# A change to a kernel

A Trainium2 kernel in raw Bass. Each change is traced through the code before it is run; then its result is given, and at the end why.

## The inputs

From the reference program:

~~~python
D_MODEL = 1024
BATCH = 1
SEQ = 1024
DEPTH = 1
CHUNK = 64
PLE_DIM = 256
EPS = 1e-6
A_HEADS = 8
A_HEAD_DIM = 64
A_WIDTH = A_HEADS * A_HEAD_DIM
A_LOOKBACK = 8
A_BAND = A_LOOKBACK + 1
REL_CLIP = 128
N_REL = 2 * REL_CLIP + 1
B_HEADS = 4
B_KEY_DIM = 128
B_VAL_DIM = 128
B_QK_WIDTH = B_HEADS * B_KEY_DIM
B_V_WIDTH = B_HEADS * B_VAL_DIM
CONV_WIDTH = 4
B_CONV_CH = 2 * B_QK_WIDTH + B_V_WIDTH
D_FF = ((8 * D_MODEL // 3 + 255) // 256) * 256
N_BRANCH = 2
SPLIT_A = 3 * A_WIDTH
SPLIT_CONV = SPLIT_A + B_CONV_CH
SPLIT_Z = SPLIT_CONV + B_V_WIDTH
SPLIT_BETA = SPLIT_Z + B_HEADS
SPLIT_DECAY = SPLIT_BETA + B_HEADS
D_IN = SPLIT_DECAY + N_BRANCH * D_MODEL
kernel_name = "hybrid_chunked_attn_gated_deltanet_block"
_drawn_inputs = setup_inputs
def setup_inputs(seed: int = 0) -> dict:
    key = jax.random.key(seed)
    ks = jax.random.split(key, 24)
    f32 = jnp.float32
    def nrm(k, shape, scale):
        return jax.random.normal(k, shape, f32) * scale
    def gain(k, shape):
        return 1.0 + 0.1 * jax.random.normal(k, shape, f32)
    x = jax.random.normal(ks[0], (BATCH, SEQ, D_MODEL), f32)
    p = jax.random.normal(ks[1], (DEPTH, BATCH, SEQ, PLE_DIM), f32)
    g_mix = gain(ks[2], (DEPTH, D_MODEL))
    w_in = nrm(ks[3], (DEPTH, D_MODEL, D_IN), D_MODEL ** -0.5)
    conv_w = nrm(ks[4], (DEPTH, CONV_WIDTH, B_CONV_CH), CONV_WIDTH ** -0.5)
    a_log = jnp.log(jax.random.uniform(ks[5], (DEPTH, B_HEADS), f32, 1.0, 16.0))
    dt = jnp.exp(jax.random.uniform(ks[6], (DEPTH, B_HEADS), f32,
                                    np.log(1e-3), np.log(1e-1)))
    dt_bias = dt + jnp.log(-jnp.expm1(-dt))
    rel_bias = nrm(ks[7], (DEPTH, A_HEADS, N_REL), 0.1)
    w_onorm = gain(ks[8], (DEPTH, B_VAL_DIM))
    w_branch_a = nrm(ks[9], (DEPTH, A_WIDTH, D_MODEL), A_WIDTH ** -0.5)
    w_branch_b = nrm(ks[10], (DEPTH, B_V_WIDTH, D_MODEL), B_V_WIDTH ** -0.5)
    w_out = nrm(ks[11], (DEPTH, D_MODEL, D_MODEL), D_MODEL ** -0.5)
    g_ffn = gain(ks[12], (DEPTH, D_MODEL))
    w_gate_up = nrm(ks[13], (DEPTH, D_MODEL, 2 * D_FF), D_MODEL ** -0.5)
    w_down = nrm(ks[14], (DEPTH, D_FF, D_MODEL), D_FF ** -0.5)
    g_ple = gain(ks[15], (DEPTH, D_MODEL))
    w_ple_gate = nrm(ks[16], (DEPTH, D_MODEL, D_MODEL), D_MODEL ** -0.5)
    w_ple_proj = nrm(ks[17], (DEPTH, PLE_DIM, D_MODEL), PLE_DIM ** -0.5)
    g_final = gain(ks[18], (D_MODEL,))
    return {"x": x, "p": p, "g_mix": g_mix, "w_in": w_in, "conv_w": conv_w,
            "a_log": a_log, "dt_bias": dt_bias, "rel_bias": rel_bias, "w_onorm": w_onorm,
            "w_branch_a": w_branch_a, "w_branch_b": w_branch_b, "w_out": w_out,
            "g_ffn": g_ffn, "w_gate_up": w_gate_up, "w_down": w_down,
            "g_ple": g_ple, "w_ple_gate": w_ple_gate, "w_ple_proj": w_ple_proj,
            "g_final": g_final}
def setup_inputs(seed=0):
    import zlib
    import numpy as np
    out = dict(_drawn_inputs(seed))
    spreads = {}
    factors = {'rel_bias': 8.0, 'g_ple': 3.601}
    for name, (base, spread) in spreads.items():
        noise = np.random.default_rng([zlib.crc32(name.encode()), seed]).standard_normal(out[name].shape)
        drawn = base * np.exp(spread * noise) if base else spread * noise
        out[name] = __import__('jax').numpy.asarray(drawn.astype(out[name].dtype))
    for name, factor in factors.items():
        out[name] = (out[name] * factor).astype(out[name].dtype)
    return out
~~~

## The kernel

This version passes the check below. Parts that the changes do not touch are left out, as marked.

~~~python
import numpy as np
import concourse.bass as bass
from concourse import mybir
from contextlib import ExitStack
S, D, P = 1024, 1024, 128
KT = D // P
HALF = 512
TOK_TILES = S // P
CHUNK = 64
A_HEADS, A_DIM, LOOKBACK, REL_CLIP = 8, 64, 8, 128
PAIRS = A_HEADS // 2
WINDOW = 5 * P
B_HEADS, B_DIM = 4, 128
CONV = 4
D_FF = 2816
GROUPS = D_FF // (2 * P)
EPS = 1e-6
NEG = -1e30
C_IDENT, C_ONES, C_CUM, C_CHUNK, C_MASK, C_LEVEL = 0, 128, 256, 384, 512, 640
LEVELS = (1, 2, 4, 8, 16, 32)
C_EPS = C_LEVEL + 128 * len(LEVELS)
C_QKS = C_EPS + 1
N_CONST = C_QKS + 12
P_GMIX, P_GFFN, P_GPLE, P_GFIN, P_CONV = 0, 8, 16, 24, 32
P_ONORM = P_CONV + 12 * CONV
P_ALOG, P_DTB = P_ONORM + 1, P_ONORM + 5
N_PARAM = P_ONORM + 9
BLK_A, BLK_G, BLK_M = 13, 29, 45
BLK_O = BLK_M + 8
BLK_F = BLK_O + 8
BLK_PP = BLK_F + 6 * GROUPS
BLK_PG = BLK_PP + 2
N_BLK = BLK_PG + 8
JOB_A, JOB_G, JOB_M = BLK_A, BLK_G, BLK_M
JOB_O = JOB_M + 2 * 8
FILL_B = (1, 2, 1) + (2, 2) * 5 + (2, 2, 2, 2)
FILL_A = (4, 4, 3, 3, 3, 3, 3, 3, 3, 3, 2, 2, 2, 2, 2, 2, 1, 1, 2)
JOB_F = JOB_O + 8
JOB_T = JOB_F + 4 + 12 * (GROUPS - 1)
JOB_P = JOB_T + 8
def ffn_jobs(i):
    if isinstance(i, int) and i == 0:
        return [JOB_F + c for c in range(4)], []
    base = JOB_F + 4 + (i - 1) * 12
    return [base + 3 * c for c in range(4)], [base + 3 * (n // 2) + 1 + n % 2 for n in range(8)]
def cuts(counts):
    ends = [sum(counts[:n + 1]) for n in range(len(counts))]
    return list(zip([0] + ends, ends))
def hybrid_block(nc, x_t, p_t, blocks, consts_d, params_d, bias_d, out_t, spill):
    f32, f32r = mybir.dt.float32, mybir.dt.float32r
    ALU, ACT, AX = mybir.AluOpType, mybir.ActivationFunctionType, mybir.AxisListType
    ds = bass.ds
    ctx = ExitStack()
    with ctx:
        BASE = 16512
        K = 1024
        def at(name, shape, dt, offset):
            return nc.alloc_sbuf_tensor_at(name, shape, dt, offset=BASE + offset)
        def sem(name):
            return ctx.enter_context(nc.semaphore(name))
# ... lines 61 to 86 left out
        def tiny(name, n, dt=f32):
            off[0] += 32
            return at(name, [P, n], dt, off[0] - 32)
# ... lines 90 to 104 left out
        def four(name):
            return at(name, [P, 4, P], f32, next(spot))
        (kn, vn, gb, gamb, dtmp, decT, pT_, aT, qg, gk, kdec, vtok, T, TT, Ns, nwk, w_, state) = (
            four(n) for n in "kn vn gb gamb dtmp decT pT aT qg gk kdec vtok T TT Ns nwk w state".split())
# ... lines 109 to 113 left out
        g_log = at("g_log", [P, 32], f32, 203 * K + 128)
        neg_gc = at("neg_gc", [P, 32], f32, 203 * K + 256)
        gam = at("gam", [P, 32], f32, 203 * K + 384)
        kds = at("kds", [P, 32], f32, 203 * K + 512)
        gdiff = at("gdiff", [P, 32], f32, 203 * K + 640)
        bd_rows = at("bd_rows", [8, S], f32, 195 * K)
        stage = [at(f"stage{n}", [P, S], f32, 195 * K + 4 * K * n) for n in range(2)]
        osq = [at(f"osq{n}", [P, S], f32, 64 * K + 4 * K * n) for n in range(2)]
        oln = [at(f"oln{n}", [P, S], f32, (72, 84)[n] * K) for n in range(2)]
# ... lines 123 to 137 left out
        ones = consts[:, C_ONES:C_ONES + P]
        cum = consts[:, C_CUM:C_CUM + P]
        chunk_ones = consts[:, C_CHUNK:C_CHUNK + P]
        decay_mask = consts[:, C_MASK:C_MASK + P]
        level = [consts[:, C_LEVEL + P * n:C_LEVEL + P * (n + 1)] for n in range(len(LEVELS))]
        eps_col = consts[:, C_EPS:C_EPS + 1]
        def heads(a):
            return a.unsqueeze(1).to_broadcast([P, 4, P])
        acc = [ctx.enter_context(nc.psum_tensor(f"acc{n}", [P, HALF], f32)) for n in range(2)]
        pair_a = ctx.enter_context(nc.psum_tensor("pair_a", [P, 1024], f32))
        pair_b = ctx.enter_context(nc.psum_tensor("pair_b", [P, 1024], f32))
        one = [ctx.enter_context(nc.psum_tensor(f"one{n}", [P, HALF], f32)) for n in range(2)]
        def bank(n):
            t = (pair_a, pair_a, pair_b, pair_b, one[0], one[1])[n]
            c = (0, HALF, 0, HALF, 0, 0)[n]
            return t[:, c:c + HALF]
        def bank4(n):
            return bank(n).rearrange("p (h i) -> p h i", h=4)
        def sems(names):
            return [sem(n) for n in names.split()]
        smalls_loaded, hi_made, lo_made, acc_ready = sems("smalls_loaded hi_made lo_made acc_ready")
# ... lines 159 to 164 left out
        conv_done, silu_done, l2_sq, l2_sum, l2_ln, l2_inv, l2_done = sems(
            "conv_done silu_done l2_sq l2_sum l2_ln l2_inv l2_done")
        bd_ready, bd_scaled, bd_ln, neg_a_made, g_made, gc_ready, gc_read, gc_made = sems(
            "bd_ready bd_scaled bd_ln neg_a_made g_made gc_ready gc_read gc_made")
        (tiles_in, gb_made, gcb_ready, kk_ready, tok_ready, gamb_made, dtmp_made, dec_made, aT_made, vtok_made,
         keys_made, tt0_made, t0_ready, t0_made, aoff_made, n_ready, n_made, tn_ready, t_updated, wk_ready, nwk_made,
         wv_ready, w_made, o_ready, ds_ready, state_made, o_made, state_init) = sems(
            "tiles_in gb_made gcb_ready kk_ready tok_ready gamb_made dtmp_made dec_made aT_made vtok_made "
            "keys_made tt0_made t0_ready t0_made aoff_made n_ready n_made tn_ready t_updated wk_ready nwk_made "
            "wv_ready w_made o_ready ds_ready state_made o_made state_init")
        bias_loaded = sems("bias_loaded0 bias_loaded1")
        spilled = [sem(f"spilled{s}") for s in range(2)]
        gates_loaded = [sem(f"gates_loaded{s}") for s in range(2)]
# ... lines 178 to 187 left out
        class Num:
            def __init__(self, reg, step, base):
                self.reg, self.step, self.base = reg, step, base
            def __add__(self, n):
                return Num(self.reg, self.step, self.base + n)
            @property
            def parity(self):
                return self.base % 2
            @property
            def value(self):
                return self.base if self.reg is None else self.reg * self.step + self.base
            @property
            def turn(self):
                return self.base // 2 if self.reg is None else self.reg * (self.step // 2) + self.base // 2
        def num(n):
            return Num(None, 0, n)
        def lin(reg, step, base):
            return base if reg is None else reg * step + base
        def flat(t):
            return t[:, :, :].rearrange("p a b -> p (a b)")
        def half_of(h):
            return slice(h * HALF, (h + 1) * HALF)
        def settle(eng):
            eng.wait_ge(smalls_loaded, 32)
        def split_hi(act, n, dst, free):
            act.wait_ge(raw_loaded[n.parity], (n.turn + 1) * 16)
            if free is not None:
                act.wait_ge(acc_ready, free)
            nc.scalar.activation(dst, raw[n.parity][:, :], ACT.Copy).then_inc(hi_made, 1)
        def split_lo(pool, n, dst, hi):
            pool.wait_ge(hi_made, (n + 1).value)
            nc.gpsimd.tensor_tensor(dst, raw[n.parity][:, :], hi.bitcast(f32), ALU.subtract).then_inc(lo_made, 1)
        def fetch_hi(act, n, free):
            split_hi(act, n, flat(w_hi[n.parity]), free)
        def fetch_lo(pool, n):
            split_lo(pool, n, flat(w_lo[n.parity]), flat(w_hi[n.parity]))
        def fetch_down_hi(act, n, g, free):
            for r in range(2):
                split_hi(act, n + r, dw_hi[g][:, r, :], free)
        def fetch_down_lo(pool, n, g):
            for r in range(2):
                split_lo(pool, n + r, dw_lo[g][:, r, :], dw_hi[g][:, r, :])
        def project(pe, job, w, src, ks, block_no=None, source_wait=None, between=None):
            if block_no is not None:
                pe.wait_ge(lo_made, (block_no + 1).value)
            for half in range(2):
                if not (isinstance(job, int) and job == 0):
                    pe.wait_ge(acc_read[half], job)
                for n, (kw, kx) in enumerate(ks):
                    if source_wait is not None and half == 0:
                        source_wait(n)
                    for a, b in ((0, 0), (0, 1), (1, 0)):
                        last = nc.tensor.matmul(acc[half][:, :], w[a](kw), src[b][:, kx, half_of(half)],
                                                start=(n == 0 and a == b), stop=(n == len(ks) - 1 and a == 1))
                last.then_inc(acc_ready, 1)
                if half == 0 and between is not None:
                    between()
        def fill(pe, jobs, cut):
            for s in range(*cut):
                n, half, k = jobs[s // 16], s % 16 // 8, s % 8
                if s % 16 == 0:
                    pe.wait_ge(lo_made, (n + 1).value)
                if k == 0:
                    pe.wait_ge(acc_read[half], n.value)
                for a, b in ((w_hi, h_hi), (w_hi, h_lo), (w_lo, h_hi)):
                    last = nc.tensor.matmul(acc[half][:, :], a[n.parity][:, k, :], b[:, k, half_of(half)],
                                            start=(k == 0 and b is h_hi and a is w_hi), stop=(k == 7 and a is w_lo))
                if k == 7:
                    last.then_inc(acc_ready, 1)
        def spills(jobs):
            return jobs * 16 + 16
        def stage_out(dve, n, half):
            dve.wait_ge(spilled[n.parity], spills((n + -JOB_A).turn))
            job_done(dve, n.value, half)
            nc.vector.tensor_tensor(stage[n.parity][:, half_of(half)], acc[half][:, :], rstd[:, half_of(half)],
                                    ALU.mult).then_inc(acc_read[half], 1)
        def ring(n):
            return (lambda k: w_hi[n.parity][:, k, :]), (lambda k: w_lo[n.parity][:, k, :])
        def down_w(g, j):
            return (lambda r: dw_hi[g][:, r, j * P:(j + 1) * P]), (lambda r: dw_lo[g][:, r, j * P:(j + 1) * P])
        ALL = [(k, k) for k in range(8)]
        hx, h2x, mgx = (h_hi, h_lo), (h2_hi, h2_lo), (mg_hi, mg_lo)
        def job_done(eng, job, half):
            eng.wait_ge(acc_ready, job * 2 + (half + 1))
        def evacuated(eng, job, half):
            eng.wait_ge(acc_read[half], job + 1)
        def stat_sum(pe, ss):
            for half in range(2):
                last = nc.tensor.matmul(pair_a[:, half_of(half)], ones, ss[:, half_of(half)], start=True, stop=True)
            last.then_inc(stat_ready, 1)
        def stat_rstd(act, n, scratch):
            act.wait_ge(stat_ready, n)
            nc.scalar.activation(scratch[:, :], pair_a[:, :], ACT.Ln, bias=eps_col, scale=1.0 / D)
            act.drain()
            nc.scalar.activation(rstd[:, :], scratch[:, :], ACT.Exp, scale=-0.5).then_inc(rstd_ready, 1)
        def residual_hi(act, job, j, half, gcol, count):
            act.wait_ge(acc_read[half], job + 1)
            nc.scalar.activation(h2_hi[:, j, half_of(half)], x_sb[:, j, half_of(half)], ACT.Copy,
                                 scale=params[:, gcol + j:gcol + j + 1]).then_inc(norm_hi, 1)
            squares(act, j, half, count)
        def squares(act, j, half, count):
            c = count + 2 * j + half
            if c >= 2:
                act.wait_ge(sq_added, c - 1)
            nc.scalar.activation(tmp[half][:, :], x_sb[:, j, half_of(half)], ACT.Square).then_inc(sq_made, 1)
        def residual_lo(dve, j, half, gcol, count):
            dve.wait_ge(norm_hi, count + 2 * j + half + 1)
            nc.vector.scalar_tensor_tensor(h2_lo[:, j, half_of(half)], x_sb[:, j, half_of(half)],
                                           params[:, gcol + j:gcol + j + 1],
                                           h2_hi[:, j, half_of(half)].bitcast(f32), ALU.mult, ALU.subtract
                                           ).then_inc(norm_lo, 1)
        def add_squares(pool, j, half, count):
            c = count + 2 * j + half
            pool.wait_ge(sq_made, c + 1)
            if j == 0:
                nc.gpsimd.tensor_copy(sumsq2[:, half_of(half)], tmp[half][:, :]).then_inc(sq_added, 1)
            else:
                pool.wait_ge(sq_added, c - 1)
                nc.gpsimd.tensor_tensor(sumsq2[:, half_of(half)], sumsq2[:, half_of(half)], tmp[half][:, :],
                                        ALU.add).then_inc(sq_added, 1)
        fill_b, fill_a = cuts(FILL_B), cuts(FILL_A)
        FETCH_STEP = [max(0, [e > 16 * c for s, e in fill_a].index(True)) for c in range(3)]
        HALF_STEP = [[e >= 8 * (h + 1) for s, e in fill_a].index(True) for h in range(6)]
        HALF_PLACE = [[e >= 8 * (h + 1) for s, e in fill_b].index(True) for h in range(4)]
        block = ctx.enter_context(nc.Block())
        @block.sync
        def _(sp):
# ... lines 315 to 318 left out
            def load(i, s):
                sp.wait_ge(lo_made, i * 2 + (s - 1))
                src = blocks[ds(i * 2 + s, 1)].rearrange("a p n -> (a p) n")
                sp.dma_start(raw[s][:, :], src).then_inc(raw_loaded[s], 16)
            def store(n):
                for half in range(2):
                    sp.wait_ge(acc_read[half], (n + 1).value)
                dst = spill[ds((n + -JOB_A).value, 1)].rearrange("a p n -> (a p) n")
                sp.dma_start(dst, stage[n.parity][:, :]).then_inc(spilled[n.parity], 16)
# ... lines 328 to 345 left out
        def _(pool):
# ... lines 347 to 353 left out
            with pool.Fori(0, TOK_TILES) as t:
                n = Num(t, 2, BLK_A + 1)
                pool.wait_ge(aT_made, t + 1)
                for m in range(5):
                    g.tensor_tensor(aoff[m][:, :, :], aT[:, :, :], heads(level[m + 1]), ALU.mult
# ... lines 359 to 361 left out
            def load(dst, row, ready):
                settle(pool)
                src = spill[row] if isinstance(row, int) else spill[ds(row, 1)].rearrange("a p n -> (a p) n")
                pool.dma_start(dst[:, :], src).then_inc(ready, 16)
            for s in range(2):
                pool.wait_ge(spilled[s], spills(8))
            pool.wait_ge(o_made, 8)
            pool.wait_ge(state_made, 16)
            def load_bias(p):
                if p >= 2:
                    pool.wait_ge(sc_read, 16 * (p - 1))
                for hh in range(2):
                    pool.dma_start(biast[p % 2][hh][:, :], bias_d[2 * p + hh]).then_inc(bias_loaded[p % 2], 16)
# ... lines 375 to 397 left out
            def merge(i, ahead):
                for q in range(2):
                    fetch_lo(pool, Num(i, 2, BLK_M + q + 1))
                    if ahead:
                        pool.wait_ge(acc_read[1], i * 4 + (JOB_M + 2 * q + 2))
                        for c in range(2):
                            load(gate_sb[q][c], i * 4 + (20 + 2 * q + c), gates_loaded[q])
# ... lines 405 to 408 left out
            for j in range(8):
                fetch_lo(pool, num(BLK_O + j + 1))
                for half in range(2):
                    add_squares(pool, j, half, 0)
            def group(i, reg, gpar, step, last=False):
                n = Num(reg, 6 * step, BLK_F + 6 * i)
                for c in range(4):
# ... lines 416 to 445 left out
        def _(act):
            A = nc.scalar.activation
# ... lines 448 to 461 left out
            stat_rstd(act, 1, lnb)
            A(neg_a[:, :], params[:, P_ALOG:P_ALOG + 4], ACT.Exp).then_inc(neg_a_made, 1)
            def l2_inverse(n):
                idx = n.value
                act.wait_ge(l2_sum, idx + 1)
                A(lnb[:, :], (pair_a, pair_b)[n.parity][:, :], ACT.Ln, bias=eps_col).then_inc(l2_ln, 1)
                act.drain()
                if not (isinstance(idx, int) and idx == 0):
                    act.wait_ge(l2_done, idx)
                A(inv_l2[:, :], lnb[:, :], ACT.Exp, scale=-0.5).then_inc(l2_inv, 1)
            def conv_step(n, sq_job, inverse_prev):
                j = n.value
                fetch_hi(act, n + 2, j * 2 + 2)
                if inverse_prev:
                    l2_inverse(n + -7)
                act.wait_ge(conv_done, j)
                settle(act)
                A(mixb[:, (n + -1).value, :], conv[n.parity][:, :], ACT.Silu).then_inc(silu_done, 1)
                if sq_job:
                    act.drain()
                    A(sqv[(n + -5).parity][:, :], mixb[:, (n + -1).value, :], ACT.Square).then_inc(l2_sq, 1)
            fetch_hi(act, num(2), 2)
            for j in range(1, 6):
# ... lines 485 to 498 left out
            act.wait_ge(gc_made, 1)
            A(kds[:, :], gdiff[:, :], ACT.Exp).then_inc(gc_read, 1)
            A(sqv[1][:, :], mixb[:, 5, :], ACT.Square).then_inc(l2_sq, 1)
            with act.Fori(3, 6) as i:
# ... lines 503 to 505 left out
            l2_inverse(num(6))
            act.drain()
            l2_inverse(num(7))
            act.wait_ge(l2_done, 8)
            with act.Fori(0, TOK_TILES) as t:
                tok, n = ds(t * P, P), Num(t, 2, BLK_A + 1)
                settle(act)
                A(kn[:, :, :], mixb[:, 4:8, tok], ACT.Copy).then_inc(tiles_in, 1)
                A(vn[:, :, :], mixb[:, 0:4, tok], ACT.Copy).then_inc(tiles_in, 1)
                act.wait_ge(gcb_ready, t + 1)
                A(gamb[:, :, :], bank4(0), ACT.Exp).then_inc(gamb_made, 1)
                act.wait_ge(dtmp_made, t + 1)
                settle(act)
                for h in range(4):
                    last = A(decT[:, h, :], dtmp[:, h, :], ACT.Exp, bias=neg_gc[:, ds(t * 4 + h, 1)])
                last.then_inc(dec_made, 1)
                act.wait_ge(tok_ready, t + 1)
                A(vtok[:, :, :], bank4(4), ACT.Copy).then_inc(vtok_made, 1)
                fetch_hi(act, n + 1, n.value * 2)
                act.wait_ge(t0_ready, t + 1)
                A(T[:, :, :], bank4(5), ACT.Copy).then_inc(t0_made, 1)
                for m in range(5):
                    act.wait_ge(n_ready, t * 5 + (m + 1))
                    A(Ns[:, :, :], bank4(0), ACT.Copy).then_inc(n_made, 1)
                act.wait_ge(wk_ready, t + 1)
                A(nwk[:, :, :], bank4(3), ACT.Copy, scale=-1.0).then_inc(nwk_made, 1)
                fetch_hi(act, n + 2, n.value * 2 + 2)
                act.wait_ge(o_ready, t + 1)
                settle(act)
                A(mixb[:, 8:12, tok], bank4(5), ACT.Copy).then_inc(o_made, 1)
            act.wait_ge(state_made, 16)
            act.drain()
            for c in (0, 2):
                for d in (0, 1):
# ... lines 540 to 546 left out
                for d in (0, 1):
                    if c:
                        act.wait_ge(o_normed, d + 1)
                    A(oinv[d][:, :], oln[d][:, :], ACT.Exp, scale=-0.5).then_inc(o_inv, 1)
                act.drain()
                fetch_hi(act, num(BLK_G + 2 + c // 2), 2 * (JOB_G + 1 + c // 2))
# ... lines 553 to 594 left out
            def sigmoids(q, count):
                act.wait_ge(gates_loaded[q], count)
                for c in range(2):
                    A(gate_sb[q][c][:, :], gate_sb[q][c][:, :], ACT.Sigmoid).then_inc(gate_sig, 1)
            def merge(i, q, ahead=True):
                n, j = Num(None if isinstance(i, int) else i, 2, BLK_M + q + (2 * i if isinstance(i, int) else 0)), i * 2 + q
                fetch_hi(act, n + 1, i * 8 + (2 * JOB_M + 4 * q))
                if ahead:
                    sigmoids(1 - q, i * 32 + (32 + 32 * q))
                act.wait_ge(merged_made, j + 1)
                settle(act)
                A(mg_hi[:, j, :], prod[0][:, :], ACT.Copy).then_inc(mg_h, 1)
# ... lines 607 to 677 left out
        def _(dve):
            V = nc.vector
# ... lines 680 to 693 left out
            def l2_scale(idx, job):
                dve.wait_ge(l2_inv, idx + 1)
                STT(mixb[:, job, :], mixb[:, job, :], consts[:, ds(C_QKS + job, 1)] if not isinstance(job, int)
                    else consts[:, C_QKS + job:C_QKS + job + 1], inv_l2[:, :], ALU.mult, ALU.mult).then_inc(l2_done, 1)
            def conv_step(n, scale_prev):
# ... lines 699 to 704 left out
                for w in range(CONV):
# ... lines 706 to 708 left out
                    if w == 0:
                        if not (isinstance(j, int) and j < 3):
                            dve.wait_ge(silu_done, (n + -2).value)
                        last = TS(conv[n.parity][:, :], convin[:, 0:S], tap, None, ALU.mult)
                    else:
# ... lines 714 to 722 left out
            for j in range(1, 7):
# ... lines 724 to 738 left out
                if j == 3:
# ... lines 740 to 744 left out
                    dve.wait_ge(neg_a_made, 1)
                    STT(g4, g4, -1.0, neg_a[:, :].unsqueeze(1).to_broadcast([P, 8, 4]), ALU.mult, ALU.mult).then_inc(g_made, 1)
            for s in range(2):
                V.memset(stage[s][:, 0:1], 0.0).then_inc(spilled[s], 16)
# ... lines 749 to 757 left out
                stage_out(dve, num(JOB_A), half)
            l2_scale(6, 10)
            l2_scale(7, 11)
            V.memset(state[:, :, :], 0.0).then_inc(state_init, 1)
            dve.wait_ge(gc_read, 2)
            with dve.Fori(0, TOK_TILES) as t:
                tok = ds(t * P, P)
                jobs = [Num(t, 2, JOB_A + 1 + c) for c in range(2)]
                def stage_ended(*places):
                    for h in range(4):
                        if HALF_PLACE[h] in places:
                            stage_out(dve, jobs[h // 2], h % 2)
                def column(a):
                    return a[:, ds(t * 4, 4)].unsqueeze(2).to_broadcast([P, 4, P])
                TTs(gb[:, :, :], heads(ones), column(g_log), ALU.mult).then_inc(gb_made, 1)
                dve.wait_ge(gcb_ready, t + 1)
                dve.wait_ge(gamb_made, t + 1)
                TTs(dtmp[:, :, :], bank4(0), heads(decay_mask), ALU.add).then_inc(dtmp_made, 1)
                TTs(qg[:, :, :], mixb[:, 8:12, tok], gamb[:, :, :], ALU.mult)
                dve.wait_ge(dec_made, t + 1)
                dve.wait_ge(kk_ready, t + 1)
                for h in range(4):
                    last = STT(aT[:, h, :], decT[:, h, :], beta[:, ds(t * 4 + h, 1)], bank4(1)[:, h, :],
                               ALU.mult, ALU.mult)
                last.then_inc(aT_made, 1)
                dve.drain()
                TTs(TT[:, :, :], aT[:, :, :], heads(level[0]), ALU.mult)
                dve.drain()
                TTs(TT[:, :, :], heads(ident), TT[:, :, :], ALU.subtract).then_inc(tt0_made, 1)
                TTs(pT_[:, :, :], bank4(2), decT[:, :, :], ALU.mult)
                dve.wait_ge(tok_ready, t + 1)
                TTs(gk[:, :, :], bank4(3), column(gam), ALU.mult)
                TTs(kdec[:, :, :], bank4(3), column(kds), ALU.mult).then_inc(keys_made, 1)
                stage_ended(0, 1, 2)
                dve.wait_ge(t0_made, t + 1)
                for n in range(5):
                    dve.wait_ge(tn_ready, t * 5 + (n + 1))
                    if n < 4:
                        TTs(T[:, :, :], T[:, :, :], bank4(1), ALU.subtract)
                    TTs(TT[:, :, :], TT[:, :, :], bank4(2), ALU.subtract).then_inc(t_updated, 1)
                    stage_ended(3 + 2 * n, 4 + 2 * n)
                stage_ended(13)
                for c in range(2):
                    r = slice(c * CHUNK, (c + 1) * CHUNK)
                    dve.wait_ge(wv_ready, t * 2 + (c + 1))
                    TTs(w_[r, :, :], bank4(4)[r, :, :],
                        beta[r, ds(t * 4, 4)].unsqueeze(2).to_broadcast([CHUNK, 4, P]), ALU.mult).then_inc(w_made, 1)
                    dve.wait_ge(ds_ready, t * 2 + (c + 1))
                    end = (c + 1) * CHUNK - 1
                    for h in range(4):
                        last = STT(state[:, h, :], state[:, h, :], gamb[:, h, end:end + 1], bank4(0)[:, h, :],
                                   ALU.mult, ALU.add)
                    last.then_inc(state_made, 1)
                    stage_ended(*((14, 15), (16,))[c])
            for c in range(4):
                if c in (0, 2):
                    stage_out(dve, num(JOB_G + 1), c // 2)
                dve.wait_ge(o_inv, c + 1)
# ... lines 816 to 820 left out
            with dve.Fori(0, 2) as i:
                for q in range(2):
                    p = i * 2 + q
                    dve.wait_ge(bias_loaded[q], i * 32 + 32)
                    for u in range(19):
                        b, base = u % 2, p * 16
                        if u < 16:
# ... lines 828 to 831 left out
                            STT(sc[b][:, :width], pair_a[:, :width], A_DIM ** -0.5,
                                biast[q][u % 2][:, WINDOW - width:], ALU.mult, ALU.add).then_inc(sc_read, 1)
                            dve.drain()
                            V.tensor_reduce(nmax[:, b:b + 1], sc[b][:, :width], AX.X, ALU.max, negate=True
# ... lines 836 to 854 left out
            def gated(c):
                dve.wait_ge(z_silu, c + 1)
                TTs(mixb[:, 8 + c, :], mixb[:, 8 + c, :], z_sb[c][:, :], ALU.mult).then_inc(yb_made, 1)
            def gated_lo(c):
                dve.wait_ge(yb_h, c + 1)
                TTs(yb_lo[:, c, :], mixb[:, 8 + c, :], yb_hi[:, c, :].bitcast(f32), ALU.subtract).then_inc(yb_l, 1)
# ... lines 861 to 886 left out
            def residual(job, j, half):
                job_done(dve, job, half)
                TTs(x_sb[:, j, half_of(half)], x_sb[:, j, half_of(half)], acc[half][:, :], ALU.add
                    ).then_inc(acc_read[half], 1)
# ... lines 891 to 961 left out
        def _(pe):
            mm, tr = nc.tensor.matmul, nc.tensor.transpose
            def l2_sums(n):
                idx = n.value
                pe.wait_ge(l2_sq, idx + 1)
                if not (isinstance(idx, int) and idx < 2):
                    pe.wait_ge(l2_ln, idx + -1)
                for half in range(2):
                    last = mm((pair_a, pair_b)[n.parity][:, half_of(half)], ones, sqv[n.parity][:, half_of(half)],
                              start=True, stop=True)
                last.then_inc(l2_sum, 1)
            pe.wait_ge(smalls_loaded, 32)
            def sum_x():
                pe.wait_ge(sq0_added, 8)
                stat_sum(pe, sumsq)
            project(pe, 0, ring(num(0)), hx, ALL, num(0), lambda n: pe.wait_ge(norm_lo, n + 1), sum_x)
            for j in range(1, 7):
# ... lines 979 to 985 left out
                if j == 5:
                    pe.wait_ge(g_made, 1)
                    mm(one[1][:, 0:32], cum, g_log[:, :], start=True, stop=True)
                    mm(one[1][:, 32:64], chunk_ones, g_log[:, :], start=True, stop=True).then_inc(gc_ready, 1)
            for n in (num(7), num(8)):
                project(pe, n.value, ring(n), hx, ALL, n, None, lambda: l2_sums(n + -7))
# ... lines 992 to 995 left out
            n = num(BLK_A)
            project(pe, JOB_A, ring(n), hx, ALL, n, None, lambda: l2_sums(num(6)))
            l2_sums(num(7))
            pe.wait_ge(state_init, 1)
            pe.wait_ge(gc_made, 1)
            pe.wait_ge(gc_read, 2)
            pe.wait_ge(l2_ln, 8)
            with pe.Fori(0, TOK_TILES) as t:
                tok, jobs = ds(t * P, P), [Num(t, 2, JOB_A + 1 + c) for c in range(2)]
                place = iter(fill_b)
                pe.wait_ge(gb_made, t + 1)
                for h in range(4):
                    last = mm(bank4(0)[:, h, :], gb[:, h, :], cum, start=True, stop=True)
                last.then_inc(gcb_ready, 1)
                fill(pe, jobs, next(place))
                pe.wait_ge(tiles_in, t * 2 + 2)
                for h in range(4):
                    mm(bank4(1)[:, h, :], kn[:, h, :], kn[:, h, :], start=True, stop=True)
                for h in range(4):
                    last = mm(bank4(2)[:, h, :], kn[:, h, :], mixb[:, 8 + h, tok], start=True, stop=True)
                last.then_inc(kk_ready, 1)
                for h in range(4):
                    tr(bank4(3)[:, h, :], kn[:, h, :], ident)
                for h in range(4):
                    last = tr(bank4(4)[:, h, :], vn[:, h, :], ident)
                last.then_inc(tok_ready, 1)
                fill(pe, jobs, next(place))
                pe.wait_ge(tt0_made, t + 1)
                for h in range(4):
                    last = tr(bank4(5)[:, h, :], TT[:, h, :], ident)
                last.then_inc(t0_ready, 1)
                fill(pe, jobs, next(place))
                pe.wait_ge(t0_made, t + 1)
                for n in range(5):
                    if n == 0:
                        pe.wait_ge(dtmp_made, t + 1)
                        pe.wait_ge(keys_made, t + 1)
                    else:
                        pe.wait_ge(t_updated, t * 5 + n)
# ... lines 1035 to 1049 left out
                last.then_inc(wk_ready, 1)
                fill(pe, jobs, next(place))
                pe.wait_ge(nwk_made, t + 1)
                pe.wait_ge(vtok_made, t + 1)
                for c in range(2):
                    r = slice(c * CHUNK, (c + 1) * CHUNK)
                    if c:
                        pe.wait_ge(state_made, t * 2 + c)
                    for h in range(4):
                        mm(bank4(4)[r, h, :], TT[:, h, r], vtok[:, h, :], start=True, stop=False)
                        last = mm(bank4(4)[r, h, :], nwk[:, h, r], state[:, h, :], start=False, stop=True)
                    last.then_inc(wv_ready, 1)
                    fill(pe, jobs, next(place))
                    pe.wait_ge(w_made, t * 2 + (c + 1))
                    for h in range(4):
                        mm(bank4(5)[:, h, r], state[:, h, :], qg[:, h, r], start=True, stop=False)
                        last = mm(bank4(5)[:, h, r], w_[r, h, :], pT_[r, h, r], start=False, stop=True)
                    if c:
                        last.then_inc(o_ready, 1)
                    for h in range(4):
                        last = mm(bank4(0)[:, h, :], kdec[r, h, :], w_[r, h, :], start=True, stop=True)
                    last.then_inc(ds_ready, 1)
                    if c == 0:
                        fill(pe, jobs, next(place))
            jobs = [num(JOB_G + 1), num(JOB_G + 2)]
            pe.wait_ge(o_made, 8)
            pe.wait_ge(state_made, 16)
            for c in range(4):
                if c % 2 == 0:
                    fill(pe, jobs, (0, 8) if c == 0 else (8, 24))
# ... lines 1080 to 1148 left out
            def sum_residual(count):
                pe.wait_ge(sq_added, count)
                stat_sum(pe, sumsq2)
# ... lines 1152 to 1199 left out
def kernel(**inputs):
# ... lines 1201 to 1206 left out
    def col_blocks(w):
        k, n = w.shape[0] // P, w.shape[1] // P
        return w.reshape(k, P, n, P).transpose(2, 1, 0, 3).reshape(n, P, k * P)
# ... lines 1210 to 1215 left out
    ga, gb = col_blocks(w_in[:, o + 8:o + 8 + D]), col_blocks(w_in[:, o + 8 + D:o + 8 + 2 * D])
# ... lines 1217 to 1242 left out
    aps = [nc.dram_tensor(n, v.shape, mybir.dt.float32, kind="ExternalInput").ap() for n, v in arrays.items()]
    aps.append(nc.dram_tensor("out_t", (8, P, S), mybir.dt.float32, kind="ExternalOutput").ap())
    aps.append(nc.dram_tensor("spill", (JOB_M - JOB_A, P, S), mybir.dt.float32, kind="Internal").ap())
# ... lines 1246 to 1249 left out
~~~

## The check

Each version is built for the chip and then run in the instruction-level simulator with its race detector on. The run must end, and the outputs must be finite and agree with the reference within bounds. A version can fail by a data race, a semaphore race, a deadlock, NaN or inf, wrong values, a read of memory that it has not written, or a refusal by the build. The simulator fills memory that was never written with NaN and refuses most reads of bytes that still belong to an earlier tile.

## Change 1, to the kernel above

~~~diff
--- before.py
+++ after.py
@@ -33,7 +33,7 @@
 N_BLK = BLK_PG + 8
 JOB_A, JOB_G, JOB_M = BLK_A, BLK_G, BLK_M
 JOB_O = JOB_M + 2 * 8
-FILL_B = (1, 2, 1) + (2, 2) * 5 + (2, 2, 2, 2)
+FILL_B = (1, 4, 2) + (2, 2) * 5 + (1, 1, 2, 1)
 FILL_A = (4, 4, 3, 3, 3, 3, 3, 3, 3, 3, 2, 2, 2, 2, 2, 2, 1, 1, 2)
 JOB_F = JOB_O + 8
 JOB_T = JOB_F + 4 + 12 * (GROUPS - 1)
@@ -116,6 +116,7 @@
         gam = at("gam", [P, 32], f32, 203 * K + 384)
         kds = at("kds", [P, 32], f32, 203 * K + 512)
         gdiff = at("gdiff", [P, 32], f32, 203 * K + 640)
+        g_end = at("g_end", [P, 2, 4], f32, 203 * K + 768)
         bd_rows = at("bd_rows", [8, S], f32, 195 * K)
         stage = [at(f"stage{n}", [P, S], f32, 195 * K + 4 * K * n) for n in range(2)]
         osq = [at(f"osq{n}", [P, S], f32, 64 * K + 4 * K * n) for n in range(2)]
@@ -166,12 +167,12 @@
             "conv_done silu_done l2_sq l2_sum l2_ln l2_inv l2_done")
         bd_ready, bd_scaled, bd_ln, neg_a_made, g_made, gc_ready, gc_read, gc_made = sems(
             "bd_ready bd_scaled bd_ln neg_a_made g_made gc_ready gc_read gc_made")
-        (tiles_in, gb_made, gcb_ready, kk_ready, tok_ready, gamb_made, dtmp_made, dec_made, aT_made, vtok_made,
+        (tiles_in, gb_made, gcb_ready, kk_ready, tok_ready, gamb_made, dtmp_made, dec_made, aT_made, qg_made, vtok_made,
          keys_made, tt0_made, t0_ready, t0_made, aoff_made, n_ready, n_made, tn_ready, t_updated, wk_ready, nwk_made,
-         wv_ready, w_made, o_ready, ds_ready, state_made, o_made, state_init) = sems(
-            "tiles_in gb_made gcb_ready kk_ready tok_ready gamb_made dtmp_made dec_made aT_made vtok_made "
+         wv_ready, w_made, o_ready, ds_ready, state_made, o_made) = sems(
+            "tiles_in gb_made gcb_ready kk_ready tok_ready gamb_made dtmp_made dec_made aT_made qg_made vtok_made "
             "keys_made tt0_made t0_ready t0_made aoff_made n_ready n_made tn_ready t_updated wk_ready nwk_made "
-            "wv_ready w_made o_ready ds_ready state_made o_made state_init")
+            "wv_ready w_made o_ready ds_ready state_made o_made")
         bias_loaded = sems("bias_loaded0 bias_loaded1")
         spilled = [sem(f"spilled{s}") for s in range(2)]
         gates_loaded = [sem(f"gates_loaded{s}") for s in range(2)]
@@ -201,6 +202,8 @@
                 return self.base // 2 if self.reg is None else self.reg * (self.step // 2) + self.base // 2
         def num(n):
             return Num(None, 0, n)
+        def tile_job(t, c):
+            return num(JOB_A + 1 + c + 2 * t) if isinstance(t, int) else Num(t, 2, JOB_A + 1 + c)
         def lin(reg, step, base):
             return base if reg is None else reg * step + base
         def flat(t):
@@ -366,7 +369,7 @@
             for s in range(2):
                 pool.wait_ge(spilled[s], spills(8))
             pool.wait_ge(o_made, 8)
-            pool.wait_ge(state_made, 16)
+            pool.wait_ge(state_made, 17)
             def load_bias(p):
                 if p >= 2:
                     pool.wait_ge(sc_read, 16 * (p - 1))
@@ -506,22 +509,25 @@
             l2_inverse(num(6))
             act.drain()
             l2_inverse(num(7))
-            act.wait_ge(l2_done, 8)
-            with act.Fori(0, TOK_TILES) as t:
-                tok, n = ds(t * P, P), Num(t, 2, BLK_A + 1)
+            def tile_in(t):
+                tok = ds(t * P, P)
                 settle(act)
                 A(kn[:, :, :], mixb[:, 4:8, tok], ACT.Copy).then_inc(tiles_in, 1)
                 A(vn[:, :, :], mixb[:, 0:4, tok], ACT.Copy).then_inc(tiles_in, 1)
+            def tile_gamma(t):
                 act.wait_ge(gcb_ready, t + 1)
-                A(gamb[:, :, :], bank4(0), ACT.Exp).then_inc(gamb_made, 1)
+                A(gamb[:, :, :], bank4(3), ACT.Exp).then_inc(gamb_made, 1)
+            def tile_decay(t):
                 act.wait_ge(dtmp_made, t + 1)
                 settle(act)
                 for h in range(4):
                     last = A(decT[:, h, :], dtmp[:, h, :], ACT.Exp, bias=neg_gc[:, ds(t * 4 + h, 1)])
                 last.then_inc(dec_made, 1)
+            def tile(t, last_tile):
+                tok = ds(t * P, P)
                 act.wait_ge(tok_ready, t + 1)
                 A(vtok[:, :, :], bank4(4), ACT.Copy).then_inc(vtok_made, 1)
-                fetch_hi(act, n + 1, n.value * 2)
+                fetch_hi(act, tile_job(t, 1), tile_job(t, 0).value * 2)
                 act.wait_ge(t0_ready, t + 1)
                 A(T[:, :, :], bank4(5), ACT.Copy).then_inc(t0_made, 1)
                 for m in range(5):
@@ -529,11 +535,23 @@
                     A(Ns[:, :, :], bank4(0), ACT.Copy).then_inc(n_made, 1)
                 act.wait_ge(wk_ready, t + 1)
                 A(nwk[:, :, :], bank4(3), ACT.Copy, scale=-1.0).then_inc(nwk_made, 1)
-                fetch_hi(act, n + 2, n.value * 2 + 2)
+                fetch_hi(act, tile_job(t, 2), tile_job(t, 1).value * 2)
+                if not last_tile:
+                    tile_in(t + 1)
+                    act.wait_ge(qg_made, t + 1)
+                    tile_gamma(t + 1)
+                    tile_decay(t + 1)
                 act.wait_ge(o_ready, t + 1)
                 settle(act)
                 A(mixb[:, 8:12, tok], bank4(5), ACT.Copy).then_inc(o_made, 1)
-            act.wait_ge(state_made, 16)
+            act.wait_ge(l2_done, 8)
+            tile_in(0)
+            tile_gamma(0)
+            tile_decay(0)
+            with act.Fori(0, TOK_TILES - 1) as t:
+                tile(t, False)
+            tile(TOK_TILES - 1, True)
+            act.wait_ge(state_made, 17)
             act.drain()
             for c in (0, 2):
                 for d in (0, 1):
@@ -758,22 +776,27 @@
                 stage_out(dve, num(JOB_A), half)
             l2_scale(6, 10)
             l2_scale(7, 11)
-            V.memset(state[:, :, :], 0.0).then_inc(state_init, 1)
+            V.memset(state[:, :, :], 0.0).then_inc(state_made, 1)
             dve.wait_ge(gc_read, 2)
-            with dve.Fori(0, TOK_TILES) as t:
+            def column(a, t):
+                return a[:, ds(t * 4, 4)].unsqueeze(2).to_broadcast([P, 4, P])
+            def tile_log(t):
+                TTs(gb[:, :, :], heads(ones), column(g_log, t), ALU.mult).then_inc(gb_made, 1)
+            def tile_masked(t):
+                dve.wait_ge(gcb_ready, t + 1)
+                dve.wait_ge(gamb_made, t + 1)
+                TTs(dtmp[:, :, :], bank4(3), heads(decay_mask), ALU.add).then_inc(dtmp_made, 1)
+            def tile(t, last_tile):
+                jobs = [tile_job(t, c) for c in range(2)]
                 tok = ds(t * P, P)
-                jobs = [Num(t, 2, JOB_A + 1 + c) for c in range(2)]
                 def stage_ended(*places):
                     for h in range(4):
                         if HALF_PLACE[h] in places:
                             stage_out(dve, jobs[h // 2], h % 2)
-                def column(a):
-                    return a[:, ds(t * 4, 4)].unsqueeze(2).to_broadcast([P, 4, P])
-                TTs(gb[:, :, :], heads(ones), column(g_log), ALU.mult).then_inc(gb_made, 1)
-                dve.wait_ge(gcb_ready, t + 1)
-                dve.wait_ge(gamb_made, t + 1)
-                TTs(dtmp[:, :, :], bank4(0), heads(decay_mask), ALU.add).then_inc(dtmp_made, 1)
+                dve.drain()
                 TTs(qg[:, :, :], mixb[:, 8:12, tok], gamb[:, :, :], ALU.mult)
+                V.tensor_copy(g_end[:, :, :], gamb[:, :, CHUNK - 1::CHUNK].rearrange("p h c -> p c h")
+                              ).then_inc(qg_made, 1)
                 dve.wait_ge(dec_made, t + 1)
                 dve.wait_ge(kk_ready, t + 1)
                 for h in range(4):
@@ -786,8 +809,8 @@
                 TTs(TT[:, :, :], heads(ident), TT[:, :, :], ALU.subtract).then_inc(tt0_made, 1)
                 TTs(pT_[:, :, :], bank4(2), decT[:, :, :], ALU.mult)
                 dve.wait_ge(tok_ready, t + 1)
-                TTs(gk[:, :, :], bank4(3), column(gam), ALU.mult)
-                TTs(kdec[:, :, :], bank4(3), column(kds), ALU.mult).then_inc(keys_made, 1)
+                TTs(gk[:, :, :], bank4(3), column(gam, t), ALU.mult)
+                TTs(kdec[:, :, :], bank4(3), column(kds, t), ALU.mult).then_inc(keys_made, 1)
                 stage_ended(0, 1, 2)
                 dve.wait_ge(t0_made, t + 1)
                 for n in range(5):
@@ -796,6 +819,8 @@
                         TTs(T[:, :, :], T[:, :, :], bank4(1), ALU.subtract)
                     TTs(TT[:, :, :], TT[:, :, :], bank4(2), ALU.subtract).then_inc(t_updated, 1)
                     stage_ended(3 + 2 * n, 4 + 2 * n)
+                    if n == 3 and not last_tile:
+                        tile_log(t + 1)
                 stage_ended(13)
                 for c in range(2):
                     r = slice(c * CHUNK, (c + 1) * CHUNK)
@@ -803,12 +828,18 @@
                     TTs(w_[r, :, :], bank4(4)[r, :, :],
                         beta[r, ds(t * 4, 4)].unsqueeze(2).to_broadcast([CHUNK, 4, P]), ALU.mult).then_inc(w_made, 1)
                     dve.wait_ge(ds_ready, t * 2 + (c + 1))
-                    end = (c + 1) * CHUNK - 1
                     for h in range(4):
-                        last = STT(state[:, h, :], state[:, h, :], gamb[:, h, end:end + 1], bank4(0)[:, h, :],
+                        last = STT(state[:, h, :], state[:, h, :], g_end[:, c, h:h + 1], bank4(0)[:, h, :],
                                    ALU.mult, ALU.add)
                     last.then_inc(state_made, 1)
+                    if c == 0 and not last_tile:
+                        tile_masked(t + 1)
                     stage_ended(*((14, 15), (16,))[c])
+            tile_log(0)
+            tile_masked(0)
+            with dve.Fori(0, TOK_TILES - 1) as t:
+                tile(t, False)
+            tile(TOK_TILES - 1, True)
             for c in range(4):
                 if c in (0, 2):
                     stage_out(dve, num(JOB_G + 1), c // 2)
@@ -996,30 +1027,32 @@
             n = num(BLK_A)
             project(pe, JOB_A, ring(n), hx, ALL, n, None, lambda: l2_sums(num(6)))
             l2_sums(num(7))
-            pe.wait_ge(state_init, 1)
             pe.wait_ge(gc_made, 1)
             pe.wait_ge(gc_read, 2)
             pe.wait_ge(l2_ln, 8)
-            with pe.Fori(0, TOK_TILES) as t:
-                tok, jobs = ds(t * P, P), [Num(t, 2, JOB_A + 1 + c) for c in range(2)]
-                place = iter(fill_b)
+            def tile_cumulate(t):
                 pe.wait_ge(gb_made, t + 1)
                 for h in range(4):
-                    last = mm(bank4(0)[:, h, :], gb[:, h, :], cum, start=True, stop=True)
+                    last = mm(bank4(3)[:, h, :], gb[:, h, :], cum, start=True, stop=True)
                 last.then_inc(gcb_ready, 1)
-                fill(pe, jobs, next(place))
+            def tile(t, last_tile):
+                tok, jobs = ds(t * P, P), [tile_job(t, c) for c in range(2)]
+                place = iter(fill_b)
                 pe.wait_ge(tiles_in, t * 2 + 2)
                 for h in range(4):
                     mm(bank4(1)[:, h, :], kn[:, h, :], kn[:, h, :], start=True, stop=True)
                 for h in range(4):
                     last = mm(bank4(2)[:, h, :], kn[:, h, :], mixb[:, 8 + h, tok], start=True, stop=True)
                 last.then_inc(kk_ready, 1)
+                fill(pe, jobs, next(place))
+                pe.wait_ge(dtmp_made, t + 1)
                 for h in range(4):
                     tr(bank4(3)[:, h, :], kn[:, h, :], ident)
                 for h in range(4):
                     last = tr(bank4(4)[:, h, :], vn[:, h, :], ident)
                 last.then_inc(tok_ready, 1)
                 fill(pe, jobs, next(place))
+                pe.wait_ge(vtok_made, t + 1)
                 pe.wait_ge(tt0_made, t + 1)
                 for h in range(4):
                     last = tr(bank4(5)[:, h, :], TT[:, h, :], ident)
@@ -1028,7 +1061,7 @@
                 pe.wait_ge(t0_made, t + 1)
                 for n in range(5):
                     if n == 0:
-                        pe.wait_ge(dtmp_made, t + 1)
+                        pe.wait_ge(state_made, t * 2 + 1)
                         pe.wait_ge(keys_made, t + 1)
                     else:
                         pe.wait_ge(t_updated, t * 5 + n)
@@ -1050,11 +1083,13 @@
                 last.then_inc(wk_ready, 1)
                 fill(pe, jobs, next(place))
                 pe.wait_ge(nwk_made, t + 1)
+                if not last_tile:
+                    tile_cumulate(t + 1)
                 pe.wait_ge(vtok_made, t + 1)
                 for c in range(2):
                     r = slice(c * CHUNK, (c + 1) * CHUNK)
                     if c:
-                        pe.wait_ge(state_made, t * 2 + c)
+                        pe.wait_ge(state_made, t * 2 + 2)
                     for h in range(4):
                         mm(bank4(4)[r, h, :], TT[:, h, r], vtok[:, h, :], start=True, stop=False)
                         last = mm(bank4(4)[r, h, :], nwk[:, h, r], state[:, h, :], start=False, stop=True)
@@ -1071,9 +1106,13 @@
                     last.then_inc(ds_ready, 1)
                     if c == 0:
                         fill(pe, jobs, next(place))
+            tile_cumulate(0)
+            with pe.Fori(0, TOK_TILES - 1) as t:
+                tile(t, False)
+            tile(TOK_TILES - 1, True)
             jobs = [num(JOB_G + 1), num(JOB_G + 2)]
             pe.wait_ge(o_made, 8)
-            pe.wait_ge(state_made, 16)
+            pe.wait_ge(state_made, 17)
             for c in range(4):
                 if c % 2 == 0:
                     fill(pe, jobs, (0, 8) if c == 0 else (8, 24))
~~~

### Trace

1. The diff, hunk by hunk.
 - `FILL_B` gets new counts, which feed `cuts` and `HALF_PLACE`.
 - `g_end` [P,2,4] is placed at 203K+768.
 - `qg_made` is new and `state_init` is gone. Helper `tile_job(t, c)` is added.
 - Pool waits for `state_made` 17 instead of 16.
 - ACT splits the loop into `tile_in`, `tile_gamma`, `tile_decay` and `tile`. Tile t+1's kn, vn, gamb and decT are made before tile t's `o_made`. `gamb` is read from bank 3.
 - DVE: the memset increments `state_made`. `tile_log` and `tile_masked` move into the previous tile, and the state update reads `g_end`.
 - PE: `tile_cumulate` writes bank 3. Waits on `dtmp_made`, `vtok_made` and `state_made` move or appear. Tile 7 is peeled off on three engines.

2. Fill counts. Old sum: 4+20+8 = 32. New sum: 7+20+5 = 32, again 17 entries. PE calls `next(place)` after kk, after tok, after t0, ten times in the n loop, after wk, twice in c=0 and once in c=1, which is 17. The new ends are 1,5,7,9,11,13,15,17,19,21,23,25,27,28,29,31,32. `HALF_PLACE` becomes 3, 7, 11, 16. DVE covers 3 at n=0, 7 at n=2, 11 at n=4 and 16 after c=1, so all four halves are staged.

3. Can a fill block on an accumulator? Place 3 (steps 7..8) starts half 1 and needs the previous tile's last half, staged by `stage_ended(16)` at the end of DVE's tile t-1. Place 7 starts job 1 half 0 and needs the half staged at n=0. Place 11 starts job 1 half 1 and needs the one staged at n=2. Each staging waits only for an earlier place, so there is no cycle.

4. Weight ring. `tile_job(0,1)` is block 15, fetched under `acc_ready` 28, so job 13 is done. `tile_job(t,2)` waits for job `tile_job(t,0)`, finished at place 7 before wk. For int 7, `num(28+c)` has the parity of base 14+c, and its turn is 14 = 7+7 for c = 0 and 1. Values agree with the register form.

5. `state_made`. The memset gives 1 and each tile gives 2, all on DVE. At tile t, n=0, PE waits 2t+1: 1 for t=0, 7 for t=3, 15 for t=7. This covers the initial state and the c=1 read of bank 0 in tile t-1. At c=1 it waits 2t+2, the c=0 update. The final total is 17, matching the three final waits.

6. Bank 3, in order, for tile t. `tile_cumulate` writes it, ACT reads for gamb, and DVE reads for dtmp after `gamb_made`. PE transposes kn into it only after `dtmp_made, t + 1`. DVE reads gk and kdec, and `keys_made` is waited at n=0. Then wk goes in (its matmul lines are left out; ACT's `bank4(3)` read after `wk_ready` shows the bank), ACT reads nwk, PE waits `nwk_made, t + 1`, and the next cumulate writes. At tile 0 the previous user of pair_b is the l2 sum, closed by `l2_ln, 8`. ACT and DVE never read this bank together, which the Trainium skill on PSUM names a collision even for two reads.

7. Bank 5 is more delicate. Previously `tiles_in` of tile t+1 followed ACT's o copy, and this ordered `tr(bank4(5), TT)` after that read. Now `tile_in(t + 1)` comes before the copy. Does anything replace that order? PE now has `pe.wait_ge(vtok_made, t + 1)` ahead of the transpose. ACT makes vtok of tile t+1 after the o copy of tile t, and the PSUM page of the Trainium skill calls ScalarE's queue strict FIFO. The added wait restores the order.

8. Other banks. Bank 0 had `dtmp_made` before n=0. It no longer holds the cumulate, and its last reader is the state update of step 5. Bank 4 takes vn after PE waited `w_made` 2t+2. Banks 1 and 2 are rewritten by kk at the tile top. Their last DVE readers signal `t_updated`, waited at n=1..4, and the final TT update must be seen before `mm(..., TT[...])`; that last wait is in the left-out lines, unchanged. In any case `w_made` 2t+2, waited in c=1, follows it on DVE.

9. kn and vn are overwritten early. Their PE readers end at the increment of `tok_ready`, which ACT awaited at its tile start. Neither name appears in later printed reads. vn is then replaced by vtok.

10. gamb is overwritten at `tile_gamma(t + 1)`. Readers in tile t are qg and the `g_end` copy. `qg_made` sits on the second, and DVE runs in order, so the first is covered. The old late read, `gamb[:, h, end:end + 1]`, now goes to `g_end`. Slice 63::64 of 128 gives elements 63 and 127, [P,4,2], rearranged to [P,2,4]; `g_end[:, c, h:h + 1]` is the right value for c. The scalar is read after the `dve.drain()` behind aT, so it is not the stale read the Vector page of the Trainium skill warns of.

11. `g_end` bytes: gdiff ends at 203K+768 and `g_end` takes 32 bytes. Its end is 16512+207872+800 = 225184, below 229376. Lines 109-113 and 123-137, which place other tensors, are left out. Nothing printed overlaps during the loop.

12. dtmp is rewritten in c=0 after DVE passed `dec_made, t + 1`, so ACT has read it. decT for t+1 waits `dtmp_made`, later on DVE than pT_ and aT. gb at n=3 is rewritten after `gcb_ready, t + 1` was awaited. qg of t+1 follows `ds_ready` 2t+2, behind PE's reads. The drain before qg covers `l2_scale` at tile 0.

13. mixb: ACT writes columns of tile t in rows 8:12 while PE and DVE may read columns of tile t+1 there. The bytes differ, so exact tracking finds no overlap.

14. Deadlock search around c=0 of tile t. DVE's `tile_masked(t + 1)` needs `gcb_ready`, which PE gave before the c loop, and gamb from ACT. ACT needs only earlier `qg_made`, `gcb_ready` and the weight fetch with job 0 finished. `gb_made` comes from n=3, before PE's cumulate. PE at c=1 waits for a `state_made` that precedes `tile_masked`. No cycle. Tile 7 skips all lookahead on the three engines together, and each of gb, gcb, gamb, dtmp and dec totals 8.

15. Build: `(t + 1) * P` extends the register form `t * P` that the kernel already uses in `ds(t * P, P)`. Largest index (6+1)*4+3 = 31 of 32 columns. Peeling grows the code only.

16. Weighing: each removed order has a replacement in the printed lines. The riskiest new access is the TT transpose into bank 5 against the o copy, closed by the wait on `vtok_made`; next is gamb's early overwrite, closed by `qg_made`. What remains is the unseen placement near `g_end`. The forecast is a pass.

Verdict before the run: it passes the check (chance of passing: 88 in 100).

### Result

The version passed the check.

## Why change 1 passed

A near version failed with a data race:

~~~text
RaceCondition: Single-core race (core 0)
WRITE(g_end_132) without proper synchronization with prior op READ(g_end_132) which is DVE instruction #149, but this WRITE is only synchronized with DVE instructions through #148.
[cut]
~~~

From that version to this one:

~~~diff
--- before.py
+++ after.py
@@ -34,5 +34,5 @@
 JOB_A, JOB_G, JOB_M = BLK_A, BLK_G, BLK_M
 JOB_O = JOB_M + 2 * 8
-FILL_B = (1, 3, 3) + (2, 2) * 5 + (1, 1, 2, 1)
+FILL_B = (1, 4, 2) + (2, 2) * 5 + (1, 1, 2, 1)
 FILL_A = (4, 4, 3, 3, 3, 3, 3, 3, 3, 3, 2, 2, 2, 2, 2, 2, 1, 1, 2)
 JOB_F = JOB_O + 8
@@ -794,4 +794,5 @@
                         if HALF_PLACE[h] in places:
                             stage_out(dve, jobs[h // 2], h % 2)
+                dve.drain()
                 TTs(qg[:, :, :], mixb[:, 8:12, tok], gamb[:, :, :], ALU.mult)
                 V.tensor_copy(g_end[:, :, :], gamb[:, :, CHUNK - 1::CHUNK].rearrange("p h c -> p c h")
@@ -1052,4 +1053,5 @@
                 last.then_inc(tok_ready, 1)
                 fill(pe, jobs, next(place))
+                pe.wait_ge(vtok_made, t + 1)
                 pe.wait_ge(tt0_made, t + 1)
                 for h in range(4):
~~~

The easiest break is reuse of `g_end`. At c=1 the four state updates read `g_end[:, c, h:h + 1]`; the next tile's `V.tensor_copy(g_end[:, :, :], ...)` overwrites it. The near version had no `dve.drain()` before qg. Its message says that WRITE(g_end_132) follows a READ by DVE #149 while being synchronized only through #148. The copy is the only printed writer and the state updates the only printed readers; #149 is the h=0 update at c=1. The drain now stands between that read and the copy.

The rule comes from the message: the checker does not take DVE program order as ordering an overwrite after a read. The Trainium skill's Vector page measures only stale same-engine read-after-write, so whether the missing drain would hurt a chip is not run.

The second added line, `pe.wait_ge(vtok_made, t + 1)`, guards bank 5: ACT copies o of tile t before making vtok of tile t+1, and only then may PE transpose TT there. The near version's message shows nothing about that line, and a version without it alone is not run. The `FILL_B` edit leaves `HALF_PLACE` at 3, 7, 11, 16.

The trace in hindsight. The forecast was right. Step 7 closed bank 5 and step 10 closed gamb, but no step tested the overwrite of `g_end` against the previous tile's c=1 reads. Step 12 credited the drain only with covering `l2_scale` at tile 0; its role in the near version's message was missed.

Step 3 is false in "Each staging waits only for an earlier place": `stage_out` also begins with `dve.wait_ge(spilled[n.parity], spills((n + -JOB_A).turn))`, which SP's store meets.

Recounted and correct: 17 fills summing to 32, `state_made` 1, 7, 15 and 17, end byte 225184. Steps 2, 6 and 8 lean on the left-out n loop and wk lines. The pass settles, for the simulator, the unseen placement near `g_end` raised in step 11.

To carry over. When a loop gains a small saved buffer that one engine both writes and reads, check the next trip's write against the last trip's final read on that same engine, and find the drain or wait between them.
